# Interleaving the mLSTM head's score, memory-query, memory-update and denominator matmuls with the two output-gate projection tiles, with matching reordering on ScalarE and VectorE

A Trainium2 kernel in raw Bass, reviewed for correctness before it was run.

## The reference

~~~python
import math
import jax, jax.numpy as jnp
from jax import lax
import numpy as np
D_MODEL = 2048
BATCH = 1
SEQ = 256
DEPTH = 1
DEC_BATCH = 8
DEC_SEQ = 4
PAST_LEN = 2048
PAGE_SIZE = 128
D_MIX = D_MODEL
D_MLSTM = D_MIX // 2
N_HEADS = 4
HEAD_DIM = D_MLSTM // N_HEADS
D_CONV = D_MIX - D_MLSTM
CONV_WIDTH = 31
D_FF = 5632
CHUNK = 64
EPS = 1e-6
FFN_RES = 0.5
D_IN = 4 * D_MLSTM + 2 * D_CONV + 2 * N_HEADS
kernel_name = "hymba_mlstm_conformerconv_macaron_step"
def rmsnorm(x, g):
    xf = x.astype(jnp.float32)
    y = xf * lax.rsqrt(jnp.mean(xf * xf, axis=-1, keepdims=True) + EPS)
    return (y * g.astype(jnp.float32)).astype(x.dtype)
def layernorm(x, g, b):
    xf = x.astype(jnp.float32)
    mu = jnp.mean(xf, axis=-1, keepdims=True)
    var = jnp.mean(jnp.square(xf - mu), axis=-1, keepdims=True)
    y = (xf - mu) * lax.rsqrt(var + EPS)
    return (y * g.astype(jnp.float32) + b.astype(jnp.float32)).astype(x.dtype)
def swiglu(x, w_gate, w_up, w_down):
    return (jax.nn.silu(x @ w_gate) * (x @ w_up)) @ w_down
def mlstm_chunkwise(q, k, v, ig, lf, C0, n0, m0):
    B, T, H, Dh = q.shape
    L = math.gcd(T, CHUNK)
    nc = T // L
    def to_chunks(a):
        return jnp.moveaxis(a.reshape((B, nc, L) + a.shape[2:]), 1, 0)
    mask = jnp.tril(jnp.ones((L, L), dtype=bool))
    def step(carry, inp):
        C, n, m = carry
        qc, kc, vc, igc, lfc = inp
        bt = jnp.cumsum(lfc, axis=1).transpose(0, 2, 1)
        it = igc.transpose(0, 2, 1)
        D = bt[..., :, None] - bt[..., None, :] + it[..., None, :]
        D = jnp.where(mask, D, -jnp.inf)
        inter = bt + m[..., None]
        m_t = jnp.maximum(inter, jnp.max(D, axis=-1))
        w_intra = jnp.exp(D - m_t[..., None])
        w_inter = jnp.exp(inter - m_t)
        s = jnp.einsum('blhd,bshd->bhls', qc, kc) * w_intra
        num = (jnp.einsum('bhls,bshd->blhd', s, vc)
               + jnp.einsum('blhd,bhde->blhe', qc, C) * w_inter.transpose(0, 2, 1)[..., None])
        den = jnp.sum(s, axis=-1) + jnp.einsum('blhd,bhd->bhl', qc, n) * w_inter
        denom = jnp.maximum(jnp.abs(den), jnp.exp(-m_t))
        h = num / denom.transpose(0, 2, 1)[..., None]
        m_new = m_t[..., -1]
        g_state = jnp.exp(bt[..., -1] + m - m_new)
        g_keys = jnp.exp(bt[..., -1:] - bt + it - m_new[..., None])
        C_new = g_state[..., None, None] * C + jnp.einsum('bhs,bshd,bshe->bhde', g_keys, kc, vc)
        n_new = g_state[..., None] * n + jnp.einsum('bhs,bshd->bhd', g_keys, kc)
        return (C_new, n_new, m_new), h
    xs = (to_chunks(q), to_chunks(k), to_chunks(v), to_chunks(ig), to_chunks(lf))
    (C, n, m), hs = lax.scan(step, (C0, n0, m0), xs)
    h = jnp.moveaxis(hs, 0, 1).reshape(B, T, H, Dh)
    return h, C, n, m
def conformer_conv(a, b, conv_state, w_dw, b_dw, g_ln, b_ln):
    u = a * jax.nn.sigmoid(b)
    up = jnp.concatenate([conv_state.astype(u.dtype), u], axis=1)
    y = lax.conv_general_dilated(up, w_dw[:, None, :].astype(u.dtype), window_strides=(1,),
                                 padding='VALID', dimension_numbers=('NWC', 'WIO', 'NWC'),
                                 feature_group_count=D_CONV) + b_dw
    y = jax.nn.silu(layernorm(y, g_ln, b_ln))
    return y, up[:, -(CONV_WIDTH - 1):, :]
def layer(x, C0, n0, m0, conv0, p):
    B, T, _ = x.shape
    x = x + FFN_RES * rmsnorm(swiglu(rmsnorm(x, p['g_ffn1_pre']), p['w_ffn1_gate'], p['w_ffn1_up'],
                                     p['w_ffn1_down']), p['g_ffn1_post'])
    h = rmsnorm(x, p['g_mix_pre'])
    proj = h @ p['w_in']
    sizes = [D_MLSTM] * 4 + [D_CONV] * 2 + [N_HEADS] * 2
    cuts = np.cumsum(sizes)[:-1].tolist()
    q, k, v, o, ga, gb, ig, fg = jnp.split(proj, cuts, axis=-1)
    f32 = jnp.float32
    qh = q.astype(f32).reshape(B, T, N_HEADS, HEAD_DIM)
    kh = k.astype(f32).reshape(B, T, N_HEADS, HEAD_DIM) * (HEAD_DIM ** -0.5)
    vh = v.astype(f32).reshape(B, T, N_HEADS, HEAD_DIM)
    i_pre = ig.astype(f32) + p['b_igate'].astype(f32)
    log_f = jax.nn.log_sigmoid(fg.astype(f32) + p['b_fgate'].astype(f32))
    hm, C, n, m = mlstm_chunkwise(qh, kh, vh, i_pre, log_f, C0.astype(f32), n0.astype(f32), m0.astype(f32))
    hm = (jax.nn.sigmoid(o.astype(f32)) * hm.reshape(B, T, D_MLSTM)).astype(x.dtype)
    hc, conv_new = conformer_conv(ga, gb, conv0, p['w_dw'], p['b_dw'], p['g_conv_ln'], p['b_conv_ln'])
    mix = jnp.concatenate([hm, hc.astype(x.dtype)], axis=-1) @ p['w_out']
    x = x + rmsnorm(mix, p['g_mix_post'])
    x = x + FFN_RES * rmsnorm(swiglu(rmsnorm(x, p['g_ffn2_pre']), p['w_ffn2_gate'], p['w_ffn2_up'],
                                     p['w_ffn2_down']), p['g_ffn2_post'])
    return x, C, n, m, conv_new
def setup_inputs(seed: int = 0) -> dict:
    key = jax.random.key(seed)
    ks = iter(jax.random.split(key, 40))
    nrm = lambda shape, s: jax.random.normal(next(ks), shape, jnp.float32) * s
    gain = lambda shape: 1.0 + nrm(shape, 0.05)
    Lr = DEPTH
    b_f = jnp.broadcast_to(jnp.linspace(3.0, 6.0, N_HEADS, dtype=jnp.float32), (Lr, N_HEADS)) + nrm((Lr, N_HEADS), 0.01)
    return {
        "x_prompt": nrm((BATCH, SEQ, D_MODEL), 1.0),
        "x_sample": nrm((DEC_BATCH, DEC_SEQ, D_MODEL), 1.0),
        "state_mlstm_C": nrm((Lr, DEC_BATCH, N_HEADS, HEAD_DIM, HEAD_DIM), 0.1),
        "state_mlstm_n": nrm((Lr, DEC_BATCH, N_HEADS, HEAD_DIM), 0.1),
        "state_mlstm_m": nrm((Lr, DEC_BATCH, N_HEADS), 1.0),
        "state_conv": nrm((Lr, DEC_BATCH, CONV_WIDTH - 1, D_CONV), 0.5),
        "g_ffn1_pre": gain((Lr, D_MODEL)),
        "w_ffn1_gate": nrm((Lr, D_MODEL, D_FF), D_MODEL ** -0.5),
        "w_ffn1_up": nrm((Lr, D_MODEL, D_FF), D_MODEL ** -0.5),
        "w_ffn1_down": nrm((Lr, D_FF, D_MODEL), D_FF ** -0.5),
        "g_ffn1_post": gain((Lr, D_MODEL)),
        "g_mix_pre": gain((Lr, D_MODEL)),
        "w_in": nrm((Lr, D_MODEL, D_IN), D_MODEL ** -0.5),
        "b_igate": nrm((Lr, N_HEADS), 0.1),
        "b_fgate": b_f,
        "w_dw": nrm((Lr, CONV_WIDTH, D_CONV), CONV_WIDTH ** -0.5),
        "b_dw": nrm((Lr, D_CONV), 0.02),
        "g_conv_ln": gain((Lr, D_CONV)),
        "b_conv_ln": nrm((Lr, D_CONV), 0.02),
        "w_out": nrm((Lr, D_MIX, D_MODEL), D_MIX ** -0.5),
        "g_mix_post": gain((Lr, D_MODEL)),
        "g_ffn2_pre": gain((Lr, D_MODEL)),
        "w_ffn2_gate": nrm((Lr, D_MODEL, D_FF), D_MODEL ** -0.5),
        "w_ffn2_up": nrm((Lr, D_MODEL, D_FF), D_MODEL ** -0.5),
        "w_ffn2_down": nrm((Lr, D_FF, D_MODEL), D_FF ** -0.5),
        "g_ffn2_post": gain((Lr, D_MODEL)),
    }
def reference(x_prompt, x_sample, state_mlstm_C, state_mlstm_n, state_mlstm_m, state_conv,
              g_ffn1_pre, w_ffn1_gate, w_ffn1_up, w_ffn1_down, g_ffn1_post,
              g_mix_pre, w_in, b_igate, b_fgate, w_dw, b_dw, g_conv_ln, b_conv_ln, w_out, g_mix_post,
              g_ffn2_pre, w_ffn2_gate, w_ffn2_up, w_ffn2_down, g_ffn2_post):
    sdt = state_mlstm_C.dtype
    Bp = x_prompt.shape[0]
    xp, xs = x_prompt, x_sample
    Cp_l, np_l, mp_l, cp_l = [], [], [], []
    Cs_l, ns_l, ms_l, cs_l = [], [], [], []
    for l in range(DEPTH):
        p = {
            'g_ffn1_pre': g_ffn1_pre[l], 'w_ffn1_gate': w_ffn1_gate[l], 'w_ffn1_up': w_ffn1_up[l],
            'w_ffn1_down': w_ffn1_down[l], 'g_ffn1_post': g_ffn1_post[l],
            'g_mix_pre': g_mix_pre[l], 'w_in': w_in[l], 'b_igate': b_igate[l], 'b_fgate': b_fgate[l],
            'w_dw': w_dw[l], 'b_dw': b_dw[l], 'g_conv_ln': g_conv_ln[l], 'b_conv_ln': b_conv_ln[l],
            'w_out': w_out[l], 'g_mix_post': g_mix_post[l],
            'g_ffn2_pre': g_ffn2_pre[l], 'w_ffn2_gate': w_ffn2_gate[l], 'w_ffn2_up': w_ffn2_up[l],
            'w_ffn2_down': w_ffn2_down[l], 'g_ffn2_post': g_ffn2_post[l],
        }
        C0 = jnp.zeros((Bp, N_HEADS, HEAD_DIM, HEAD_DIM), jnp.float32)
        n0 = jnp.zeros((Bp, N_HEADS, HEAD_DIM), jnp.float32)
        m0 = jnp.zeros((Bp, N_HEADS), jnp.float32)
        conv0 = jnp.zeros((Bp, CONV_WIDTH - 1, D_CONV), xp.dtype)
        xp, Cp, npp, mp, cp = layer(xp, C0, n0, m0, conv0, p)
        xs, Cs, ns, ms, cs = layer(xs, state_mlstm_C[l], state_mlstm_n[l], state_mlstm_m[l], state_conv[l], p)
        Cp_l.append(Cp.astype(sdt)); np_l.append(npp.astype(sdt)); mp_l.append(mp.astype(sdt)); cp_l.append(cp.astype(sdt))
        Cs_l.append(Cs.astype(sdt)); ns_l.append(ns.astype(sdt)); ms_l.append(ms.astype(sdt)); cs_l.append(cs.astype(sdt))
    return (xp, xs,
            jnp.stack(Cp_l), jnp.stack(np_l), jnp.stack(mp_l), jnp.stack(cp_l),
            jnp.stack(Cs_l), jnp.stack(ns_l), jnp.stack(ms_l), jnp.stack(cs_l))
_drawn_inputs = setup_inputs
def setup_inputs(seed=0):
    import zlib
    import numpy as np
    out = dict(_drawn_inputs(seed))
    spreads = {}
    factors = {'b_dw': 3.473, 'b_conv_ln': 7.614, 'g_ffn2_post': 3.455}
    for name, (base, spread) in spreads.items():
        noise = np.random.default_rng([zlib.crc32(name.encode()), seed]).standard_normal(out[name].shape)
        drawn = base * np.exp(spread * noise) if base else spread * noise
        out[name] = __import__('jax').numpy.asarray(drawn.astype(out[name].dtype))
    for name, factor in factors.items():
        out[name] = (out[name] * factor).astype(out[name].dtype)
    return out
~~~

## The kernel before

This version passed the check below.

Parts that the change does not touch are left out, as marked.

~~~python
from contextlib import ExitStack
import concourse.bass as bass
import concourse.mybir as mybir
import numpy as np
F32 = mybir.dt.float32
F32R = mybir.dt.float32r
ALU = mybir.AluOpType
ACT = mybir.ActivationFunctionType
AX_X = mybir.AxisListType.X
P = 128
D_MODEL = 2048
D_FF = 5632
SEQ = 256
NB, NT = 8, 4
NS = NB * NT
TOK = SEQ + NS
H, DH = 4, 256
DC = DH // P
D_MLSTM = H * DH
D_CONV = D_MODEL - D_MLSTM
TAPS = 31
HIST = TAPS - 1
EPS = 1e-6
XC = D_MODEL // P
CC = D_CONV // P
CH = 8
SLOTS = 4
PIECE = CH * P
FF_HALVES = (24, 20)
HEAD_TILES = 12
LOOK = 3
UP_PIECES = [2 * n * XC // CH for n in FF_HALVES]
DOWN_PIECES = [XC * n // CH for n in FF_HALVES]
FFN_PIECES = sum(UP_PIECES) + sum(DOWN_PIECES)
FFN_TILES = sum(2 * n + XC for n in FF_HALVES)
GATE_P, GATE_T = FFN_PIECES, FFN_TILES
HEAD_P, HEAD_T = GATE_P + XC // CH, GATE_T + 1
OUT_P, OUT_T = HEAD_P + H * HEAD_TILES * XC // CH, HEAD_T + H * HEAD_TILES
FFN2_P, FFN2_T = OUT_P + XC * XC // CH, OUT_T + XC
PIECES = FFN2_P + FFN_PIECES
GAINS = ("g_ffn1_pre", "g_ffn1_post", "g_mix_pre", "g_mix_post", "g_ffn2_pre", "g_ffn2_post")
V_TAP = len(GAINS) * XC
V_BDW = V_TAP + CC * TAPS
V_GLN = V_BDW + CC
V_BLN = V_GLN + CC
VEC = V_BLN + CC
R_BM, R_EM, R_GK, R_WI, ROWS = 0, TOK, 2 * TOK, 3 * TOK, 3 * TOK + NS
PADT = 1 + SEQ + NB * (1 + NT)
UP_W = HIST + SEQ + NB * (HIST + NT)
NEW_C = HIST * (1 + NB)
# ... lines 51 to 64 left out
def hybrid_layer_kernel(nc, stream, x_in, vecs, gate_vec, c_in, n_in, conv_in,
                        y_out, cp_out, np_out, cs_out, ns_out, m_out, conv_out):
    with ExitStack() as ctx:
        def sb(name, shape, dt=F32):
            return ctx.enter_context(nc.sbuf_tensor(name, shape, dt))
        def sem(name):
            return ctx.enter_context(nc.semaphore(name))
# ... lines 72 to 105 left out
        C = place("C", [P, NB, DC, DH])
# ... lines 107 to 111 left out
        mrun = place("mrun", [H, PADT], F32, c_at + 5 * pad_bytes)
        cpr = place("cpr", [P, DC, DH])
        rows = place("rows", [H, ROWS])
        rowc = place("rowc", [H, TOK])
        bc = place("bc", [P, ROWS])
        vtok = place("vtok", [P, 2, DH])
        ktg = place("ktg", [P, 2, DH])
        vs = place("vs", [NS, DH])
        ksm = place("ksm", [NS, NB, DH])
        wt = place("wt", [P, SEQ + P + NS])
        st = place("st", [P, SEQ + P + NS])
        upad = place("upad", [P, 2, UP_W])
        hist = place("hist", [P, 2, NB * HIST])
# ... lines 125 to 133 left out
        gv = place("gv", [H, 2 + NB])
        n0 = place("n0", [P, H, DC, NB])
        nns = place("nns", [P, H, DC, NB])
        nnp = place("nnp", [P, H, DC])
        nred = place("nred", [P, DC, NB])
        qwn = place("qwn", [P, DC, NS])
        qct = place("qct", [NS, DH])
        mout = place("mout", [H, 1 + NB])
        assert arena[0] <= nc.sbuf_usable_end, (arena, nc.sbuf_usable_end)
        print('FREE', nc.sbuf_usable_end-arena[0])
        sq8 = qkvo[:, :, :, :].rearrange("p a b t -> p (a b) t")
        sg8 = C[:, :, :, :].rearrange("p b c e -> p (b c e)")[:, 0:CC * TOK].rearrange("p (c t) -> p c t", c=CC)
        bank = [ctx.enter_context(nc.psum_tensor(f"bank{i}", [P, 512], F32)) for i in range(8)]
        landed = [sem(f"piece_landed{s}") for s in range(SLOTS)]
        x_landed = [sem(f"x_landed{c}") for c in range(4)]
        vec_landed, small_landed = sem("vec_landed"), sem("small_landed")
        hi_ready = sem("hi_ready")
        lo_ready = [sem("lo_ready_even"), sem("lo_ready_odd")]
        piece_done = sem("piece_done")
        tile_evicted = sem("tile_evicted")
        consts_ready = sem("consts_ready")
# ... lines 155 to 167 left out
        newc_ready, conv_done, ysum_added = sem("newc_ready"), sem("conv_done"), sem("ysum_added")
        w_exp, w_ready = sem("w_exp"), sem("w_ready")
        tr_done, tr_evicted, gkm_ready, qw_ready, den_ready = (
            sem("tr_done"), sem("tr_evicted"), sem("gkm_ready"), sem("qw_ready"), sem("den_ready"))
        qc_done, qc_evicted, cu_done, cu_evicted = (sem("qc_done"), sem("qc_evicted"), sem("cu_done"),
                                                    sem("cu_evicted"))
        sc_done, st_ready, num_done, hm_num = sem("sc_done"), sem("st_ready"), sem("num_done"), sem("hm_num")
        osig_ready, hm_ready, hm_hi, mix_ready, kg_ready, kg_read = (
            sem("osig_ready"), sem("hm_ready"), sem("hm_hi"), sem("mix_ready"), sem("kg_ready"), sem("kg_read"))
# ... lines 177 to 225 left out
        def _(pe):
            def tile_start(T, per, i):
                if i is not None or T >= 4:
                    pe.wait_ge(tile_evicted, at(T - 3, per, i))
            def piece_start(g, per, i):
                pe.wait_ge(lo_ready[g % 2], at(g // 2 + 1, per // 2, i))
            def multiply(T, g, j, k, mov_hi, mov_lo, first, last):
                out = bank[T % 4][:, 0:TOK]
                wh = whi[:, g % SLOTS, j * P:(j + 1) * P]
                wl = wlo[:, g % SLOTS, j * P:(j + 1) * P]
                pe.matmul(out, wh, mov_hi[:, k, :], start=first, stop=False)
                pe.matmul(out, wh, mov_lo[:, k, :], start=False, stop=False)
                return pe.matmul(out, wl, mov_hi[:, k, :], start=False, stop=last)
            def project(T, g, tper, gper, i, x_from=None):
                tile_start(T, tper, i)
                for n in range(XC // CH):
                    piece_start(g + n, gper, i)
                    for j in range(CH):
                        k = n * CH + j
                        if x_from is not None:
                            pe.wait_ge(x_ready, x_from + k + 1)
                        last = multiply(T, g + n, j, k, xh, xl, k == 0, k == XC - 1)
                    last.then_inc(piece_done, 1)
            def column_sums(n, out, src):
                pe.matmul(out, ones[:, :], src, start=True, stop=True).then_inc(norm_sum, 1)
            def down(T, g, per_tile, tiles, n_chunks, tper, gper, i, h_from):
                for f in range(tiles * n_chunks):
                    t, k = divmod(f, n_chunks)
                    if k == 0:
                        tile_start(T + t, tper, i)
                    if f % CH == 0:
                        piece_start(g + f // CH, gper, i)
                        pe.wait_ge(h_ready, h_from + min(n_chunks, k + CH))
                    last = multiply(T + t, g + f // CH, f % CH, k, hh, hl, k == 0, k == n_chunks - 1)
                    if f % CH == CH - 1:
                        last.then_inc(piece_done, 1)
            def ffn(g, T, h_from, x_from, norm_at):
                for half, n in enumerate(FF_HALVES):
                    start = 0
                    if half == 0:
                        for q in range(4):
                            project(T + q, g + 2 * q, 0, 0, None, x_from if q == 0 else None)
                            if q == 0:
                                pe.wait_ge(ssq_added, norm_at)
                                column_sums(0, bank[4][:, 0:TOK], ssq[:, :])
                        start = 1
                    with pe.Fori(start, n // 2) as i:
                        for q in range(4):
                            project(T + q, g + 2 * q, 4, 8, i)
                    T, g = T + 2 * n, g + UP_PIECES[half]
                    tiles = 4 if half == 0 else 8
                    with pe.Fori(0, XC // tiles) as i:
                        down(T, g, 0, tiles, n, tiles, tiles * n // CH, i, h_from)
                    T, g, h_from = T + XC, g + DOWN_PIECES[half], h_from + n
                return g, T
# ... lines 281 to 287 left out
            def broadcast_rows(h):
                pe.wait_ge(args_ready, 1)
                pe.wait_ge(rows_ready, 4)
                pe.wait_ge(sel_ready, at(1, 1, h))
                pe.wait_ge(tile_evicted, at(HEAD_T + 1, HEAD_TILES, h))
                pe.wait_ge(norm_var, 3)
                half = ROWS // 2
                pe.matmul(bank[5][:, 0:half], sel[:, :], rows[:, 0:half], start=True, stop=True).then_inc(rowsT_done, 1)
                pe.matmul(bank[6][:, 0:half], sel[:, :], rows[:, half:ROWS], start=True, stop=True).then_inc(rowsT_done, 1)
                I4 = ident[0:H, 0:H]
                for t in range(2):
# ... lines 299 to 302 left out
            def to_token_major(h):
                pe.wait_ge(tile_evicted, at(HEAD_T + 8, HEAD_TILES, h))
                for j, src in enumerate((2, 1)):
                    for c in range(DC):
                        mm = pe.transpose(bank[7][0:NS, (2 * j + c) * P:(2 * j + c + 1) * P],
                                          qkvo[:, src, c, SEQ:TOK], ident[:, :])
                mm.then_inc(tr_done, 1)
                pe.wait_ge(bc_ready, at(2, 2, h))
                for b, src in ((5, 2), (6, 1)):
                    for t in range(2):
                        for c in range(DC):
                            mm = pe.transpose(bank[b][:, (2 * t + c) * P:(2 * t + c + 1) * P],
                                              qkvo[:, src, c, t * P:(t + 1) * P], ident[:, :])
                    mm.then_inc(tr_done, 1)
            def query_memory(h):
                pe.wait_ge(c_landed, at(16, 16, h))
                pe.wait_ge(qw_ready, at(1, 1, h))
                pe.wait_ge(tr_evicted, at(2, 2, h))
                for b in range(NB):
                    for c in range(DC):
                        mm = pe.matmul(bank[7][0:NS, 0:DH], qm[c][:, b * NS:(b + 1) * NS], C[:, b, c, :],
                                       start=(b + c == 0), stop=(b + c == NB + DC - 2))
                mm.then_inc(qc_done, 1)
            def update_memory(h):
                for b in range(NB + 1):
                    if b >= 2:
                        pe.wait_ge(cu_evicted, at(b - 1, NB + 1, h))
                    out = bank[5 + b % 2]
                    for c in range(DC):
                        if b < NB:
                            mm = pe.matmul(out[:, c * DH:(c + 1) * DH], ksm[:, b, c * P:(c + 1) * P], vs[:, :],
                                           start=True, stop=True)
                        else:
                            for t in range(2):
                                mm = pe.matmul(out[:, c * DH:(c + 1) * DH], ktg[:, t, c * P:(c + 1) * P],
                                               vtok[:, t, :], start=(t == 0), stop=(t == 1))
                    mm.then_inc(cu_done, 1)
            def scores(h):
                pe.wait_ge(col_ready, at(1, 1, h))
                k, q = qkvo[:, 1, :, :], qkvo[:, 0, :, :]
                for lo, n, s, m, l in ((0, SEQ, 0, P, 0), (SEQ, P, P, P, P), (SEQ + P, NS, SEQ, NS, SEQ)):
                    for c in range(DC):
                        mm = pe.matmul(bank[4][0:m, lo:lo + n], k[:, c, s:s + m], q[:, c, l:l + n],
                                       start=(c == 0), stop=(c == DC - 1))
                mm.then_inc(sc_done, 1)
            def attend(h):
                pe.wait_ge(st_ready, at(1, 1, h))
                pe.wait_ge(qc_evicted, at(1, 1, h))
                out = bank[7]
                pe.matmul(out[:, 0:SEQ], ones[:, :], st[:, 0:SEQ], start=True, stop=False, skip_group_check=True)
                pe.matmul(out[:, P:SEQ], ones[:, :], st[:, SEQ:SEQ + P], start=False, stop=True, skip_group_check=True)
                pe.matmul(out[:, SEQ:TOK], ones[0:NS, :], st[0:NS, SEQ + P:SEQ + P + NS],
                          start=False, stop=False, skip_group_check=True)
                for c in range(DC):
                    mm = pe.matmul(out[:, SEQ:TOK], ones[:, :], qwn[:, c, :], start=False, stop=(c == DC - 1),
                                   skip_group_check=True)
                mm.then_inc(num_done, 1)
                pe.wait_ge(cu_evicted, at(NB + 1, NB + 1, h))
                for e in range(DC):
                    out = bank[5 + e]
                    pe.matmul(out[:, 0:SEQ], vtok[:, 0, e * P:(e + 1) * P], st[:, 0:SEQ], start=True, stop=False,
                              skip_group_check=True)
                    pe.matmul(out[:, P:SEQ], vtok[:, 1, e * P:(e + 1) * P], st[:, SEQ:SEQ + P], start=False,
                              stop=True, skip_group_check=True)
                    pe.matmul(out[:, SEQ:TOK], vs[:, e * P:(e + 1) * P], st[0:NS, SEQ + P:SEQ + P + NS],
                              start=False, stop=False, skip_group_check=True)
                    pe.matmul(out[:, SEQ:TOK], qct[:, e * P:(e + 1) * P], ident[0:NS, 0:NS],
                              start=False, stop=True, skip_group_check=True).then_inc(num_done, 1)
            with pe.Fori(0, H) as h:
                for q in range(HEAD_TILES):
                    project(HEAD_T + q, HEAD_P + 2 * q, HEAD_TILES, 2 * HEAD_TILES, h)
                    if q == 4:
                        broadcast_rows(h)
                    if q == 8:
                        to_token_major(h)
                    if q == 10:
                        query_memory(h)
                        update_memory(h)
                        scores(h)
                    if q == 11:
                        attend(h)
            def out_half(T, g, q, lo, i, conv_from=None):
                piece_start(g, 8, i)
                for j in range(CH):
                    if lo:
                        if conv_from is not None:
                            pe.wait_ge(conv_ready, conv_from + j + 1)
                        last = multiply_conv(T, g, j)
                    else:
                        last = multiply(T, g, j, j, mh, ml, j == 0, False)
                last.then_inc(piece_done, 1)
            def multiply_conv(T, g, j):
                out = bank[T % 4][:, 0:TOK]
# ... lines 396 to 398 left out
                pe.matmul(out, wh, xh[:, CC + j, :], start=False, stop=False)
                return pe.matmul(out, wl, xh[:, j, :], start=False, stop=(j == CH - 1))
            pe.wait_ge(ysum_added, 2 * H)
            pe.wait_ge(st_ready, H)
            pe.matmul(bank[4][:, 0:TOK], ones[:, :], ysum, start=True, stop=True).then_inc(ln_sum, 1)
            pe.wait_ge(mix_ready, 2 * H)
            for q in range(4):
                tile_start(OUT_T + q, 0, None)
                out_half(OUT_T + q, OUT_P + q, q, False, None)
                if q == 0:
                    pe.wait_ge(hm_num, 2 * H)
                    for c in range(CC):
                        pe.wait_ge(ln_sq, c + 1)
                        mm = pe.matmul(bank[5][:, 0:TOK], ones[:, :], sq8[:, c, :], start=(c == 0), stop=(c == CC - 1))
                    mm.then_inc(ln_sqsum, 1)
            for q in range(4):
                out_half(OUT_T + q, OUT_P + 4 + q, q, True, None, 0 if q == 0 else None)
# ... lines 416 to 427 left out
        def _(act):
            def split_hi(g, per=0, i=None):
# ... lines 430 to 432 left out
                if g >= SLOTS or i is not None:
                    act.wait_ge(piece_done, at(g - 3, per, i))
                act.activation(whi[:, g % SLOTS, :], raw[:, g % SLOTS, :], ACT.Copy).then_inc(hi_ready, 1)
            def square(src, n):
# ... lines 437 to 517 left out
            with act.Fori(0, H) as h:
                for q in range(HEAD_TILES):
                    split_hi(HEAD_P + 2 * q + 3, 2 * HEAD_TILES, h)
                    split_hi(HEAD_P + 2 * q + 4, 2 * HEAD_TILES, h)
                    if q == 0:
                        act.wait_ge(hi_ready, at(HEAD_P + 5, 2 * HEAD_TILES, h))
                        act.dma_start(hist[:, :, :], conv_in[h]).then_inc(hist_landed, 16)
                    if q in (1, 3):
                        act.wait_ge(tile_evicted, at(HEAD_T + q + 1, HEAD_TILES, h))
                        act.activation(scr[:, 2, :], scr[:, 1, :], ACT.Sigmoid).then_inc(sigb_ready, 1)
                    if q == 1:
# ... lines 529 to 539 left out
                    if q == 3:
                        act.dma_start(C[:, :, :, :], c_in[h]).then_inc(c_landed, 16)
                    if q == 4:
                        act.wait_ge(newc_ready, at(2, 2, h))
# ... lines 544 to 549 left out
                    if q == 5:
                        act.wait_ge(bc_ready, at(2, 2, h))
                        act.wait_ge(col_ready, at(1, 1, h))
                        act.activation(wt[:, 0:SEQ], bc[:, R_BM:R_BM + SEQ], ACT.Exp, bias=colc[:, 0:1])
                        act.activation(wt[:, SEQ:SEQ + P], bc[:, R_BM + P:R_BM + SEQ], ACT.Exp, bias=colc[:, 1:2])
                        act.activation(wt[0:NS, SEQ + P:SEQ + P + NS], bc[0:NS, R_BM + SEQ:R_BM + TOK], ACT.Exp,
                                       bias=cols[:, 0:1]).then_inc(w_exp, 1)
                    if q == 8:
                        act.wait_ge(tr_done, at(1, 3, h))
                        act.activation(vs[:, :], bank[7][0:NS, 0:DH], ACT.Copy)
                        act.wait_ge(gkm_ready, at(1, 1, h))
                        for b in range(NB):
                            last = act.activation(ksm[:, b, :], bank[7][0:NS, DH:2 * DH], ACT.Copy,
                                                  scale=gkm[:, b:b + 1])
                        last.then_inc(tr_evicted, 1)
                    if q == 9:
                        act.wait_ge(tr_done, at(3, 3, h))
                        act.activation(vtok[:, :, :].rearrange("p t e -> p (t e)"), bank[5][:, :], ACT.Copy)
                        for t in range(2):
                            last = act.activation(ktg[:, t, :], bank[6][:, t * DH:(t + 1) * DH], ACT.Copy,
                                                  scale=colc[:, 2 + t:3 + t])
                        last.then_inc(tr_evicted, 1)
                    if q in (10, 11):
                        o = q - 10
                        act.wait_ge(tile_evicted, at(HEAD_T + q + 1, HEAD_TILES, h))
                        act.activation(qkvo[:, 3, o, :], scr[:, o, :], ACT.Sigmoid).then_inc(osig_ready, 1)
                    if q == 10:
                        act.wait_ge(qc_done, at(1, 1, h))
                        act.activation(qct[:, :], bank[7][0:NS, 0:DH], ACT.Copy).then_inc(qc_evicted, 1)
                    if q == 11:
                        act.wait_ge(num_done, at(1, 3, h))
                        act.activation(scr[:, 2, :], bank[7][:, 0:TOK], ACT.Abs).then_inc(den_ready, 1)
                        for e in range(DC):
                            act.wait_ge(hm_ready, at(e + 1, 2, h))
                            act.activation(mh[:, h * DC + e, :], scr[:, 4 + e, :], ACT.Copy).then_inc(hm_hi, 1)
                        act.wait_ge(cu_evicted, at(NB + 1, NB + 1, h))
                        act.dma_start(cs_out[h], C[:, :, :, :]).then_inc(stored, 16)
                        act.dma_start(cp_out[h], cpr[:, :, :]).then_inc(stored, 16)
            split_hi(OUT_P + 3)
            for c in range(CC):
                act.wait_ge(ln_cent, c + 1)
# ... lines 591 to 605 left out
            def out_body(i, i0):
                for p in range(8):
                    if i is not None or p >= 4:
                        split_hi(OUT_P + p + LOOK + 8 * i0, 8, i)
                    if p >= 4:
# ... lines 611 to 623 left out
        def _(dve):
# ... lines 625 to 643 left out
            def residual(post, pre, n_x, n_new):
                for c in range(XC + 1):
# ... lines 646 to 649 left out
                    if c and pre:
                        x_lo(pre, c - 1, n_x)
            def evict_scaled(T, tper, i, out, k=None):
                src = bank[T % 4][:, 0:TOK]
                if k is None:
# ... lines 655 to 658 left out
                ins.then_inc(tile_evicted, 1)
                dve.wait_ge(tile_evicted, at(T + 1, tper, i))
            def ffn(g, T, f_from, norm_at):
                for half, n in enumerate(FF_HALVES):
                    def body(i, first):
                        for jj in range(2):
                            f = f_from + jj
                            split_lo(g + 4 * jj + 4, 8, i)
                            dve.wait_ge(piece_done, at(g + 4 * jj + 2, 8, i))
                            if first and jj == 0:
                                norm_factor(norm_at, rstd)
                            evict_scaled(T + 2 * jj, 4, i, scr[:, jj, :])
                            split_lo(g + 4 * jj + 6, 8, i)
                            dve.wait_ge(piece_done, at(g + 4 * jj + 4, 8, i))
                            evict_scaled(T + 2 * jj + 1, 4, i, scr[:, 3, :])
                            dve.wait_ge(gated, at(f + 1, 2, i))
# ... lines 675 to 695 left out
            def down_body(g, T, tiles, n, per, i, half, d0):
                t = 0
                for p in range(per):
                    split_lo(g + p + LOOK, per, i)
                    if (p + 1) * CH >= (t + 1) * n:
                        dve.wait_ge(piece_done, at(g + p + 1, per, i))
                        out = y[:, at(d0 + t, tiles, i), :]
                        src = bank[(T + t) % 4][:, 0:TOK]
# ... lines 704 to 718 left out
            split_lo(GATE_P + 4)
            dve.wait_ge(piece_done, GATE_P + 2)
            g_in, g_f, g_az, g_e, g_ln, g_lf, g_arg = (scr[0:H, k, :] for k in range(7))
            gates = bank[GATE_T % 4]
# ... lines 723 to 744 left out
            for k in range(2):
                dve.tensor_tensor(compact(rows[:, R_BM:R_BM + TOK], k), padded(bsum, k), padded(mrun, k), ALU.subtract)
                last = dve.tensor_tensor(compact(rowc[:, :], k), padded(igp, k), padded(bsum, k), ALU.subtract)
            link(last)
            dve.tensor_scalar(g_arg[:, 0:SEQ], rowc[:, 0:SEQ], rows[:, SEQ - 1:SEQ], None, ALU.add)
            bm_dec = compact(rows[:, R_BM:R_BM + TOK], 1)
# ... lines 751 to 758 left out
            def conv_taps(j, a, b):
                acc_p = scr[:, 3, 0:SEQ]
                acc_d = scr[:, 3, SEQ:TOK].rearrange("p (b t) -> p b t", b=NB)
                for k in range(a, b):
                    w = wcur[:, j, k:k + 1]
                    if k == 0:
                        dve.tensor_scalar(acc_p, up_prompt(j, SEQ), w, bcur[:, j:j + 1], ALU.mult, ALU.add)
                        ins = dve.tensor_scalar(acc_d, up_dec(j, NT), w, bcur[:, j:j + 1], ALU.mult, ALU.add)
                    else:
                        dve.scalar_tensor_tensor(out=acc_p, in0=up_prompt(j, SEQ, k), scalar=w, in1=acc_p,
                                                 op0=ALU.mult, op1=ALU.add)
                        ins = dve.scalar_tensor_tensor(out=acc_d, in0=up_dec(j, NT, k), scalar=w, in1=acc_d,
                                                       op0=ALU.mult, op1=ALU.add)
                    link(ins)
            HEAD_LINKS = 67
            with dve.Fori(0, H) as h:
                chain.enter(h, HEAD_LINKS)
                k_, v_ = qkvo[:, 1, :, :], qkvo[:, 2, :, :]
                for q in range(HEAD_TILES):
                    split_lo(HEAD_P + 2 * q + 4, 2 * HEAD_TILES, h)
                    dve.wait_ge(piece_done, at(HEAD_P + 2 * q + 2, 2 * HEAD_TILES, h))
                    T = HEAD_T + q
                    if q == 0:
                        evict_scaled(T, HEAD_TILES, h, scr[:, 0, :])
                        dve.tensor_copy(wcur[:, :, :].rearrange("p c t -> p (c t)"),
                                        vec[:, bass.ds(h * (2 * TAPS) + V_TAP, 2 * TAPS)])
                        dve.tensor_copy(bcur[:, :], vec[:, bass.ds(h * 2 + V_BDW, 2)])
                        dve.tensor_scalar(sel[:, :], ones[0:H, :], ident[0:H, bass.ds(h, 1)], None,
                                          ALU.mult).then_inc(sel_ready, 1)
                        dve.wait_ge(sel_ready, at(1, 1, h))
                    elif q == 1:
                        evict_scaled(T, HEAD_TILES, h, scr[:, 1, :])
                    elif q == 2:
                        dve.wait_ge(u_ready, at(1, 2, h))
                        evict_scaled(T, HEAD_TILES, h, scr[:, 0, :])
                        conv_taps(0, 0, 8)
                    elif q == 3:
                        evict_scaled(T, HEAD_TILES, h, scr[:, 1, :])
                        conv_taps(0, 8, 16)
                    elif q in (4, 5):
                        evict_scaled(T, HEAD_TILES, h, k_[:, q - 4, :], DH ** -0.5)
                        conv_taps(0, 16 + 8 * (q - 4), min(24 + 8 * (q - 4), TAPS))
                        if q == 4:
# ... lines 802 to 808 left out
                            dve.tensor_scalar(gkm[:, :], mask[:, :], cols[:, 1:2], None, ALU.mult)\
                                .then_inc(gkm_ready, 1)
                        else:
                            dve.tensor_copy(yc[:, h * 2, :], scr[:, 3, :]).then_inc(conv_done, 1)
                            dve.wait_ge(conv_done, at(1, 2, h))
                    elif q in (6, 7):
                        evict_scaled(T, HEAD_TILES, h, v_[:, q - 6, :])
                        dve.wait_ge(u_ready, at(2, 2, h))
                        conv_taps(1, 8 * (q - 6), 8 * (q - 5))
                    elif q in (8, 9):
                        evict_scaled(T, HEAD_TILES, h, qkvo[:, 0, q - 8, :])
                        if q == 8:
                            conv_taps(1, 16, 20)
                        else:
                            dve.wait_ge(bc_ready, at(2, 2, h))
                            wi = bc[:, R_WI:ROWS].rearrange("p (b t) -> p b t", b=NB)
                            for c in range(DC):
                                last = dve.tensor_tensor(
                                    qw[c], qkvo[:, 0, c, SEQ:TOK].rearrange("p (b t) -> p b t", b=NB), wi, ALU.mult)
                            link(last)
                            for c in range(DC):
                                last = dve.tensor_tensor(
                                    qwn[:, c, :].rearrange("p (b t) -> p b t", b=NB),
                                    qw[c],
                                    n0[:, bass.ds(h, 1), c, :].rearrange("p o b -> p b o").broadcast_to([P, NB, NT]),
                                    ALU.mult)
                            last.then_inc(qw_ready, 1)
                            conv_taps(1, 20, 26)
                    elif q == 10:
                        evict_scaled(T, HEAD_TILES, h, scr[:, 0, :])
                        for b in range(NB + 1):
                            dve.wait_ge(cu_done, at(b + 1, NB + 1, h))
                            src = bank[5 + b % 2][:, :]
                            if b < NB:
                                Cb = C[:, b, :, :].rearrange("p c e -> p (c e)")
                                g_st = bc[:, R_WI + b * NT + NT - 1:R_WI + (b + 1) * NT]
                                dve.scalar_tensor_tensor(out=Cb, in0=Cb, scalar=g_st, in1=src, op0=ALU.mult,
                                                         op1=ALU.add).then_inc(cu_evicted, 1)
                            else:
                                dve.wait_ge(stored, at(48, 48, h))
                                dve.tensor_copy(cpr[:, :, :].rearrange("p c e -> p (c e)"), src)\
                                   .then_inc(cu_evicted, 1)
                        dve.wait_ge(sc_done, at(1, 1, h))
                        dve.wait_ge(w_ready, at(1, 1, h))
                        n = SEQ + P
                        dve.tensor_tensor(st[:, 0:n], bank[4][:, 0:n], wt[:, 0:n], ALU.mult)
                        dve.tensor_tensor(st[0:NS, n:n + NS], bank[4][0:NS, n:n + NS], wt[0:NS, n:n + NS],
                                          ALU.mult).then_inc(st_ready, 1)
                        conv_taps(1, 26, TAPS)
                        dve.tensor_copy(yc[:, h * 2 + 1, :], scr[:, 3, :]).then_inc(conv_done, 1)
                        dve.wait_ge(conv_done, at(2, 2, h))
                    else:
                        evict_scaled(T, HEAD_TILES, h, scr[:, 1, :])
                        dve.wait_ge(kg_ready, at(1, 1, h))
                        dve.tensor_reduce(nnp[:, bass.ds(h, 1), :].rearrange("p o c -> p (o c)"),
                                          scr[:, 5:7, 0:SEQ], AX_X, ALU.add)
                        link(dve.tensor_reduce(nred[:, :, :].rearrange("p c b -> p (c b)"),
                                               scr[:, 5:7, SEQ:TOK].rearrange("p c (b t) -> p c b t", b=NB), AX_X,
                                               ALU.add))
                        g_st = bc[:, R_WI:ROWS].rearrange("p (b t) -> p b t", b=NB)[:, :, NT - 1:NT]
                        for c in range(DC):
                            last = dve.tensor_tensor(scr[:, 3, c * NB:(c + 1) * NB],
                                                     n0[:, bass.ds(h, 1), c, :].rearrange("p o b -> p (o b)"),
                                                     g_st.rearrange("p b t -> p (b t)"), ALU.mult)
                        link(last)
                        dve.tensor_tensor(nns[:, bass.ds(h, 1), :, :].rearrange("p o c b -> p (o c b)"),
                                          scr[:, 3, 0:DC * NB], nred[:, :, :].rearrange("p c b -> p (c b)"), ALU.add)\
                           .then_inc(nn_ready, 1)
                        dve.wait_ge(nn_ready, at(1, 1, h))
                        dve.wait_ge(den_ready, at(1, 1, h))
                        link(dve.tensor_tensor(scr[:, 2, :], scr[:, 2, :], bc[:, R_EM:R_EM + TOK], ALU.max))
                        link(dve.reciprocal(scr[:, 2, :], scr[:, 2, :]))
                        for e in range(DC):
                            dve.wait_ge(num_done, at(e + 2, 3, h))
                            dve.tensor_tensor(scr[:, 4 + e, :], bank[5 + e][:, 0:TOK], scr[:, 2, :], ALU.mult)\
                                .then_inc(hm_num, 1)
                        for e in range(DC):
                            dve.wait_ge(hm_hi, at(e + 1, 2, h))
                            dve.tensor_tensor(ml[:, h * DC + e, :], scr[:, 4 + e, :],
                                              mh[:, h * DC + e, :].bitcast(F32), ALU.subtract).then_inc(mix_ready, 1)
            chain.leave(H)
            dve.wait_ge(ln_sum, 1)
# ... lines 891 to 909 left out
            def out_body(i):
                for p in range(8):
                    if i is not None or p >= 4:
                        split_lo(OUT_P + p + LOOK, 8, i)
                    if p >= 4:
                        t = p - 4
                        dve.wait_ge(piece_done, at(OUT_P + p + 1, 8, i))
                        dve.tensor_copy(y[:, at(t, 4, i), :], bank[(OUT_T + t) % 4][:, 0:TOK]).then_inc(tile_evicted, 1)
            dve.wait_ge(stored, 32 + 48 * H)
# ... lines 919 to 928 left out
        def _(pool):
# ... lines 930 to 1008 left out
            with pool.Fori(0, H) as h:
                for q in range(HEAD_TILES):
# ... lines 1011 to 1020 left out
                    if q == 6:
                        pool.wait_ge(w_exp, at(1, 1, h))
                        pool.wait_ge(tile_evicted, at(HEAD_T + 6, HEAD_TILES, h))
                        pool.wait_ge(bc_ready, at(2, 2, h))
                        pool.tensor_tensor(scr[:, 5, :], qkvo[:, 1, 0, :], bc[:, R_GK:R_GK + TOK], ALU.mult)
# ... lines 1026 to 1034 left out
                        pool.affine_select(out=dec, in_=dec, compare_op=ALU.is_ge, fill=0.0, base=0,
                                           pattern=[[-NT, NB], [0, NT]], channel_multiplier=1).then_inc(w_ready, 1)
                    if q in (6, 10):
                        j = 0 if q == 6 else 1
# ... lines 1039 to 1085 left out
def kernel(**inputs):
# ... lines 1087 to 1126 left out
    args = {k: nc.dram_tensor(k, v.shape, F32, kind="ExternalInput").ap() for k, v in arrays.items()}
    args |= {k: nc.dram_tensor(k, s, F32, kind="ExternalOutput").ap() for k, s in outs.items()}
# ... lines 1129 to 1142 left out
~~~

## The change

The change hides the short per-head mLSTM matmuls and their evictions behind the long weight-streaming projections of tiles 10 and 11. `project` gains a `between` callback that runs after each k-chunk. The first output-gate tile carries the scores and the eight memory-query steps, and the second carries the nine memory-update steps and the denominator sums. ScalarE and VectorE are reordered to match: `st` is formed before the memory evictions, the n-state work moves into q == 10, and the denominator reciprocal runs before the last tile is evicted.

~~~diff
--- before.py
+++ after.py
@@ -139,9 +139,8 @@
         qwn = place("qwn", [P, DC, NS])
         qct = place("qct", [NS, DH])
         mout = place("mout", [H, 1 + NB])
         assert arena[0] <= nc.sbuf_usable_end, (arena, nc.sbuf_usable_end)
-        print('FREE', nc.sbuf_usable_end-arena[0])
         sq8 = qkvo[:, :, :, :].rearrange("p a b t -> p (a b) t")
         sg8 = C[:, :, :, :].rearrange("p b c e -> p (b c e)")[:, 0:CC * TOK].rearrange("p (c t) -> p c t", c=CC)
         bank = [ctx.enter_context(nc.psum_tensor(f"bank{i}", [P, 512], F32)) for i in range(8)]
         landed = [sem(f"piece_landed{s}") for s in range(SLOTS)]
@@ -235,18 +234,21 @@
                 wl = wlo[:, g % SLOTS, j * P:(j + 1) * P]
                 pe.matmul(out, wh, mov_hi[:, k, :], start=first, stop=False)
                 pe.matmul(out, wh, mov_lo[:, k, :], start=False, stop=False)
                 return pe.matmul(out, wl, mov_hi[:, k, :], start=False, stop=last)
-            def project(T, g, tper, gper, i, x_from=None):
+            def project(T, g, tper, gper, i, x_from=None, between=None):
                 tile_start(T, tper, i)
                 for n in range(XC // CH):
                     piece_start(g + n, gper, i)
                     for j in range(CH):
                         k = n * CH + j
                         if x_from is not None:
                             pe.wait_ge(x_ready, x_from + k + 1)
                         last = multiply(T, g + n, j, k, xh, xl, k == 0, k == XC - 1)
-                    last.then_inc(piece_done, 1)
+                        if j == CH - 1:
+                            last.then_inc(piece_done, 1)
+                        if between is not None:
+                            between(k)
             def column_sums(n, out, src):
                 pe.matmul(out, ones[:, :], src, start=True, stop=True).then_inc(norm_sum, 1)
             def down(T, g, per_tile, tiles, n_chunks, tper, gper, i, h_from):
                 for f in range(tiles * n_chunks):
@@ -313,40 +315,40 @@
                         for c in range(DC):
                             mm = pe.transpose(bank[b][:, (2 * t + c) * P:(2 * t + c + 1) * P],
                                               qkvo[:, src, c, t * P:(t + 1) * P], ident[:, :])
                     mm.then_inc(tr_done, 1)
-            def query_memory(h):
-                pe.wait_ge(c_landed, at(16, 16, h))
-                pe.wait_ge(qw_ready, at(1, 1, h))
-                pe.wait_ge(tr_evicted, at(2, 2, h))
-                for b in range(NB):
-                    for c in range(DC):
-                        mm = pe.matmul(bank[7][0:NS, 0:DH], qm[c][:, b * NS:(b + 1) * NS], C[:, b, c, :],
-                                       start=(b + c == 0), stop=(b + c == NB + DC - 2))
-                mm.then_inc(qc_done, 1)
-            def update_memory(h):
-                for b in range(NB + 1):
-                    if b >= 2:
-                        pe.wait_ge(cu_evicted, at(b - 1, NB + 1, h))
-                    out = bank[5 + b % 2]
-                    for c in range(DC):
-                        if b < NB:
-                            mm = pe.matmul(out[:, c * DH:(c + 1) * DH], ksm[:, b, c * P:(c + 1) * P], vs[:, :],
-                                           start=True, stop=True)
-                        else:
-                            for t in range(2):
-                                mm = pe.matmul(out[:, c * DH:(c + 1) * DH], ktg[:, t, c * P:(c + 1) * P],
-                                               vtok[:, t, :], start=(t == 0), stop=(t == 1))
-                    mm.then_inc(cu_done, 1)
+            def query_memory(h, b):
+                if b == 0:
+                    pe.wait_ge(c_landed, at(16, 16, h))
+                    pe.wait_ge(qw_ready, at(1, 1, h))
+                    pe.wait_ge(tr_evicted, at(2, 2, h))
+                for c in range(DC):
+                    mm = pe.matmul(bank[7][0:NS, 0:DH], qm[c][:, b * NS:(b + 1) * NS], C[:, b, c, :],
+                                   start=(b + c == 0), stop=(b + c == NB + DC - 2), skip_group_check=True)
+                if b == NB - 1:
+                    mm.then_inc(qc_done, 1)
+            def update_memory(h, b):
+                if b >= 2:
+                    pe.wait_ge(cu_evicted, at(b - 1, NB + 1, h))
+                out = bank[5 + b % 2]
+                for c in range(DC):
+                    if b < NB:
+                        mm = pe.matmul(out[:, c * DH:(c + 1) * DH], ksm[:, b, c * P:(c + 1) * P], vs[:, :],
+                                       start=True, stop=True)
+                    else:
+                        for t in range(2):
+                            mm = pe.matmul(out[:, c * DH:(c + 1) * DH], ktg[:, t, c * P:(c + 1) * P],
+                                           vtok[:, t, :], start=(t == 0), stop=(t == 1))
+                mm.then_inc(cu_done, 1)
             def scores(h):
                 pe.wait_ge(col_ready, at(1, 1, h))
                 k, q = qkvo[:, 1, :, :], qkvo[:, 0, :, :]
                 for lo, n, s, m, l in ((0, SEQ, 0, P, 0), (SEQ, P, P, P, P), (SEQ + P, NS, SEQ, NS, SEQ)):
                     for c in range(DC):
                         mm = pe.matmul(bank[4][0:m, lo:lo + n], k[:, c, s:s + m], q[:, c, l:l + n],
                                        start=(c == 0), stop=(c == DC - 1))
                 mm.then_inc(sc_done, 1)
-            def attend(h):
+            def denominators(h):
                 pe.wait_ge(st_ready, at(1, 1, h))
                 pe.wait_ge(qc_evicted, at(1, 1, h))
                 out = bank[7]
                 pe.matmul(out[:, 0:SEQ], ones[:, :], st[:, 0:SEQ], start=True, stop=False, skip_group_check=True)
@@ -356,8 +358,9 @@
                 for c in range(DC):
                     mm = pe.matmul(out[:, SEQ:TOK], ones[:, :], qwn[:, c, :], start=False, stop=(c == DC - 1),
                                    skip_group_check=True)
                 mm.then_inc(num_done, 1)
+            def attend(h):
                 pe.wait_ge(cu_evicted, at(NB + 1, NB + 1, h))
                 for e in range(DC):
                     out = bank[5 + e]
                     pe.matmul(out[:, 0:SEQ], vtok[:, 0, e * P:(e + 1) * P], st[:, 0:SEQ], start=True, stop=False,
@@ -368,18 +371,25 @@
                               start=False, stop=False, skip_group_check=True)
                     pe.matmul(out[:, SEQ:TOK], qct[:, e * P:(e + 1) * P], ident[0:NS, 0:NS],
                               start=False, stop=True, skip_group_check=True).then_inc(num_done, 1)
             with pe.Fori(0, H) as h:
+                def in_first_o(k):
+                    if k == CH - 1:
+                        scores(h)
+                    elif k >= CH:
+                        query_memory(h, k - CH)
+                def in_second_o(k):
+                    if k <= NB:
+                        update_memory(h, k)
+                    elif k == NB + 3:
+                        denominators(h)
                 for q in range(HEAD_TILES):
-                    project(HEAD_T + q, HEAD_P + 2 * q, HEAD_TILES, 2 * HEAD_TILES, h)
+                    project(HEAD_T + q, HEAD_P + 2 * q, HEAD_TILES, 2 * HEAD_TILES, h,
+                            between=in_first_o if q == 10 else in_second_o if q == 11 else None)
                     if q == 4:
                         broadcast_rows(h)
                     if q == 8:
                         to_token_major(h)
-                    if q == 10:
-                        query_memory(h)
-                        update_memory(h)
-                        scores(h)
                     if q == 11:
                         attend(h)
             def out_half(T, g, q, lo, i, conv_from=None):
                 piece_start(g, 8, i)
@@ -568,18 +578,19 @@
                         for t in range(2):
                             last = act.activation(ktg[:, t, :], bank[6][:, t * DH:(t + 1) * DH], ACT.Copy,
                                                   scale=colc[:, 2 + t:3 + t])
                         last.then_inc(tr_evicted, 1)
+                    if q == 11:
+                        act.wait_ge(num_done, at(1, 3, h))
+                        act.activation(scr[:, 2, :], bank[7][:, 0:TOK], ACT.Abs).then_inc(den_ready, 1)
                     if q in (10, 11):
                         o = q - 10
                         act.wait_ge(tile_evicted, at(HEAD_T + q + 1, HEAD_TILES, h))
                         act.activation(qkvo[:, 3, o, :], scr[:, o, :], ACT.Sigmoid).then_inc(osig_ready, 1)
                     if q == 10:
                         act.wait_ge(qc_done, at(1, 1, h))
                         act.activation(qct[:, :], bank[7][0:NS, 0:DH], ACT.Copy).then_inc(qc_evicted, 1)
                     if q == 11:
-                        act.wait_ge(num_done, at(1, 3, h))
-                        act.activation(scr[:, 2, :], bank[7][:, 0:TOK], ACT.Abs).then_inc(den_ready, 1)
                         for e in range(DC):
                             act.wait_ge(hm_ready, at(e + 1, 2, h))
                             act.activation(mh[:, h * DC + e, :], scr[:, 4 + e, :], ACT.Copy).then_inc(hm_hi, 1)
                         act.wait_ge(cu_evicted, at(NB + 1, NB + 1, h))
@@ -775,9 +786,10 @@
                 chain.enter(h, HEAD_LINKS)
                 k_, v_ = qkvo[:, 1, :, :], qkvo[:, 2, :, :]
                 for q in range(HEAD_TILES):
                     split_lo(HEAD_P + 2 * q + 4, 2 * HEAD_TILES, h)
-                    dve.wait_ge(piece_done, at(HEAD_P + 2 * q + 2, 2 * HEAD_TILES, h))
+                    if q < 11:
+                        dve.wait_ge(piece_done, at(HEAD_P + 2 * q + 2, 2 * HEAD_TILES, h))
                     T = HEAD_T + q
                     if q == 0:
                         evict_scaled(T, HEAD_TILES, h, scr[:, 0, :])
                         dve.tensor_copy(wcur[:, :, :].rearrange("p c t -> p (c t)"),
@@ -835,8 +847,14 @@
                             last.then_inc(qw_ready, 1)
                             conv_taps(1, 20, 26)
                     elif q == 10:
                         evict_scaled(T, HEAD_TILES, h, scr[:, 0, :])
+                        dve.wait_ge(sc_done, at(1, 1, h))
+                        dve.wait_ge(w_ready, at(1, 1, h))
+                        n = SEQ + P
+                        dve.tensor_tensor(st[:, 0:n], bank[4][:, 0:n], wt[:, 0:n], ALU.mult)
+                        dve.tensor_tensor(st[0:NS, n:n + NS], bank[4][0:NS, n:n + NS], wt[0:NS, n:n + NS],
+                                          ALU.mult).then_inc(st_ready, 1)
                         for b in range(NB + 1):
                             dve.wait_ge(cu_done, at(b + 1, NB + 1, h))
                             src = bank[5 + b % 2][:, :]
                             if b < NB:
@@ -847,19 +865,11 @@
                             else:
                                 dve.wait_ge(stored, at(48, 48, h))
                                 dve.tensor_copy(cpr[:, :, :].rearrange("p c e -> p (c e)"), src)\
                                    .then_inc(cu_evicted, 1)
-                        dve.wait_ge(sc_done, at(1, 1, h))
-                        dve.wait_ge(w_ready, at(1, 1, h))
-                        n = SEQ + P
-                        dve.tensor_tensor(st[:, 0:n], bank[4][:, 0:n], wt[:, 0:n], ALU.mult)
-                        dve.tensor_tensor(st[0:NS, n:n + NS], bank[4][0:NS, n:n + NS], wt[0:NS, n:n + NS],
-                                          ALU.mult).then_inc(st_ready, 1)
                         conv_taps(1, 26, TAPS)
                         dve.tensor_copy(yc[:, h * 2 + 1, :], scr[:, 3, :]).then_inc(conv_done, 1)
                         dve.wait_ge(conv_done, at(2, 2, h))
-                    else:
-                        evict_scaled(T, HEAD_TILES, h, scr[:, 1, :])
                         dve.wait_ge(kg_ready, at(1, 1, h))
                         dve.tensor_reduce(nnp[:, bass.ds(h, 1), :].rearrange("p o c -> p (o c)"),
                                           scr[:, 5:7, 0:SEQ], AX_X, ALU.add)
                         link(dve.tensor_reduce(nred[:, :, :].rearrange("p c b -> p (c b)"),
@@ -874,11 +884,14 @@
                         dve.tensor_tensor(nns[:, bass.ds(h, 1), :, :].rearrange("p o c b -> p (o c b)"),
                                           scr[:, 3, 0:DC * NB], nred[:, :, :].rearrange("p c b -> p (c b)"), ALU.add)\
                            .then_inc(nn_ready, 1)
                         dve.wait_ge(nn_ready, at(1, 1, h))
+                    else:
                         dve.wait_ge(den_ready, at(1, 1, h))
                         link(dve.tensor_tensor(scr[:, 2, :], scr[:, 2, :], bc[:, R_EM:R_EM + TOK], ALU.max))
                         link(dve.reciprocal(scr[:, 2, :], scr[:, 2, :]))
+                        dve.wait_ge(piece_done, at(HEAD_P + 2 * q + 2, 2 * HEAD_TILES, h))
+                        evict_scaled(T, HEAD_TILES, h, scr[:, 1, :])
                         for e in range(DC):
                             dve.wait_ge(num_done, at(e + 2, 3, h))
                             dve.tensor_tensor(scr[:, 4 + e, :], bank[5 + e][:, 0:TOK], scr[:, 2, :], ALU.mult)\
                                 .then_inc(hm_num, 1)
~~~

## The check

The check is the build for the chip, then a run in the instruction-level simulator with its race detector on. The run must end, and the outputs must be finite and agree with the reference within bounds. The ways it can end:

A. it passes
B. a data race: two accesses to the same memory (SBUF, PSUM or DRAM) that nothing orders, a PSUM bank conflict among them
C. a semaphore race: a wait that different increments can meet, or an increment or clear that is not ordered with a wait and can change what the wait sees
D. deadlock or hang: instructions wait on each other for ever, whether the build finds the cycle, the simulator stops, or the run times out
E. NaN or inf turns up in an output or on the way
F. wrong values: finite, but they differ from the reference by more than the check allows
G. a read of memory that was never written or still holds another tile's data, or an access out of bounds
H. the build refuses the kernel: no space, an operand or instruction that the hardware rules do not allow, or a check of the builder such as low-precision accumulation
I. the chip stops the program with an error

## The review, before the run

Notation: tile q of a head uses pieces 2q and 2q+1 (relative to `HEAD_P`). `tile_evicted >= HEAD_T + n` means tiles 0..n-1 have been evicted.

**Scores operands (least trusted).** `scores(h)` reads k = `qkvo[:, 1]` and q = `qkvo[:, 0]`. VectorE writes the q halves in `evict_scaled(T, HEAD_TILES, h, qkvo[:, 0, q - 8, :])` at tiles 8 and 9.

Before the change, `scores` ran after `query_memory`. That function waits `qw_ready`, which VectorE raises at q == 9 after both evictions. Now `if k == CH - 1: scores(h)` fires at k = 7 of tile 10, one step before `query_memory(h, 0)` performs the `qw_ready` wait.

Among the PE waits that precede the new position are:
- `tile_start` for tile 10: `tile_evicted >= HEAD_T + 7`, so tiles up to 6.
- `to_token_major`: `HEAD_T + 8`, so tiles up to 7.
- `piece_start` for piece 20. `HEAD_P` = 266 is even, and VectorE splits piece 2q+4 at the top of iteration q. Piece 20 is therefore ready at the start of VectorE's q = 8, before that tile's eviction.
- `col_ready >= 1 + h`. ScalarE waits for this at q == 5, before it splits pieces 15 to 17. Tile 8's eviction needs pieces 16 and 17, so `col_ready` must come before the evictions of tiles 8 and 9.

None of these covers `tile_evicted >= HEAD_T + 10`. The second `piece_start` (piece 21) comes after the callback.

Piece 19 does not help either, because tile 9 itself needs it. PE's `piece_done` from tile 9 releases the VectorE eviction, but nothing returns to PE before the scores matmuls.

The Trainium skill page "Trainium Architecture — The Big Picture" says engines run separate streams ordered only by semaphores. The VectorE write and the PE read of `qkvo[:, 0]` are therefore unordered in every head. The 24 projection matmuls of piece 20 probably give VectorE time to finish, so values may come out right, but a detector that follows semaphore ordering should object.

**Deadlock.** Query step 0 needs VectorE q = 9, which needs hi piece 22. That needs `piece_done >= HEAD_P + 19`, already met. VectorE's memory loop at q = 10 needs PE tile 11, whose piece 22 was split at VectorE q = 9. Piece 23 is the odd piece, apparently split by GpSimd at its q = 10. ScalarE's earlier `num_done` wait needs `st_ready`, now raised before the memory loop, and `qc_evicted` from its own q = 10. No cycle found.

**Semaphore counts per head.**
- `piece_done` is still one per piece.
- `cu_done` and `cu_evicted` are 9 each.
- `num_done` is 1 + 2 = 3.
- `qc_done`, `sc_done` and `den_ready` are one each.
- The links moved from q = 11 to q = 10 keep `HEAD_LINKS` at 67.

**PSUM.** Projections use banks 0–3 and the inserted work uses banks 4–7.
- Bank 7: `tr_evicted`, then `qc_done`/`qc_evicted`, then `num_done`.
- Banks 5 and 6: `cu_evicted >= b - 1` protects reuse, and the final 9 protects `attend`.
- Bank 4: `col_ready` going in, `sc_done` coming out.
- An open projection group while other banks are written is safe; `out_half` already leaves four banks open. The query group's start and stop conditions are unchanged.

**SBUF reuse.**
- `C` is updated only after `cu_done`, which follows all query reads on PE.
- `scr[:, 3]` is reused after `conv_done`.
- `scr[:, 5]` is overwritten after the linked reductions.
- ScalarE's Abs into `scr[:, 2]` no longer follows the tile-11 eviction. `num_done` follows `st_ready`, which follows VectorE's `u_ready` wait, so earlier users are finished.
- The `scr[:, 1]` eviction still precedes its sigmoid through `tile_evicted`.

**Numerics and shapes.** The arithmetic is unchanged. The callback ranges are right: 8 query steps at k = 8..15, 9 update steps at k = 0..8, and denominators at k = 11.

Chances: A 11%, B 81%, C 2%, D 2%, E 1%, F 1%, G 1%, H 1%, I 0%.

Forecast: B.

## The result

The version failed with a data race.

~~~text
RaceCondition: Single-core race (core 0)
READ(qkvo_55) without proper synchronization with prior op WRITE(qkvo_55) which is DVE instruction #557, but this READ is only synchronized with DVE instructions through #556.
Prior Instruction I-7392 : DVE TensorTensor wait:S[piece_done]>=R[DVE_tmp_7389] out=[dt.float32@qkvo_55_set:[[2304, 128], [1, 288]]] in=[dt.float32@bank1_set:[[512, 128], [1, 288]], dt.float32@rstd_set:[[288, 128], [1, 288]]] op=AluOpType.mult  update:S[tile_evicted]++1
Current Instruction I-2455 :  PE Matmult wait:S[col_ready]>=R[PE_tmp_2116] out=[dt.float32@bank4_set:[[512, 128], [1, 256]]] in=[dt.float32@qkvo_55_set:[[2304, 128], [1, 256]], dt.float32@qkvo_55_set+576:[[2304, 128], [1, 128]]] start_tensor_calc=True stop_tensor_calc=False tile_size=(128, 128) tile_position=(0, 0) 
~~~

## The repair

A later version passed the same check. Against the failing version:

~~~diff
--- before.py
+++ after.py
@@ -335,18 +335,19 @@
                         mm = pe.matmul(out[:, c * DH:(c + 1) * DH], ksm[:, b, c * P:(c + 1) * P], vs[:, :],
                                        start=True, stop=True)
                     else:
                         for t in range(2):
                             mm = pe.matmul(out[:, c * DH:(c + 1) * DH], ktg[:, t, c * P:(c + 1) * P],
                                            vtok[:, t, :], start=(t == 0), stop=(t == 1))
                 mm.then_inc(cu_done, 1)
             def scores(h):
                 pe.wait_ge(col_ready, at(1, 1, h))
+                pe.wait_ge(tile_evicted, at(HEAD_T + 10, HEAD_TILES, h))
                 k, q = qkvo[:, 1, :, :], qkvo[:, 0, :, :]
                 for lo, n, s, m, l in ((0, SEQ, 0, P, 0), (SEQ, P, P, P, P), (SEQ + P, NS, SEQ, NS, SEQ)):
                     for c in range(DC):
                         mm = pe.matmul(bank[4][0:m, lo:lo + n], k[:, c, s:s + m], q[:, c, l:l + n],
                                        start=(c == 0), stop=(c == DC - 1))
                 mm.then_inc(sc_done, 1)
             def denominators(h):
                 pe.wait_ge(st_ready, at(1, 1, h))
                 pe.wait_ge(qc_evicted, at(1, 1, h))
~~~

## Why

**The fault.** `scores(h)` was moved ahead of the waits that had ordered its query operand. It reads `qkvo[:, 0, :, :]` as the moving operand. VectorE writes that memory at tiles 8 and 9 with `evict_scaled(T, HEAD_TILES, h, qkvo[:, 0, q - 8, :])`.

Before the change, `scores(h)` ran after `query_memory(h)`, which does `pe.wait_ge(qw_ready, at(1, 1, h))`. VectorE raises `qw_ready` at q == 9, later in its stream than both evictions, so that wait also covered `scores`. The `cu_evicted` waits of `update_memory(h)`, which also ran before `scores(h)`, reach later still, into VectorE's q == 10. The change calls `scores(h)` at `if k == CH - 1`, that is k = 7 of tile 10. `query_memory(h, 0)`, which holds the `qw_ready` wait, first runs at k = 8.

**What PE had waited for at k = 7 of tile 10:**
- `tile_start` gives `tile_evicted >= HEAD_T + 7` within the head, which covers tiles 0 to 6.
- `to_token_major` gives `HEAD_T + 8`, which adds tile 7.
- `piece_start` for piece 20 waits for `split_lo(HEAD_P + 2 * q + 4, ...)` at VectorE's q = 8. That line stands before the eviction of tile 8.
- `col_ready` is the only wait inside `scores` itself. VectorE reaches the evictions of tiles 8 and 9 after it, and it says nothing about them.

**Matching the message.** A `qkvo` row holds 4 × 2 × 288 = 2304 elements. Offset 0 is therefore `qkvo[:, 0, 0, :]`, and offset 576 is `qkvo[:, 1, 0, :]`. The reader writes 256 columns of `bank4` with start set and stop clear, which is the first matmul of `scores` (c = 0).

The writer fills 288 elements at offset 0 from `bank1`. `FFN_TILES` is 120, so `HEAD_T` is 121, and tile 8 has T = 129, with 129 % 4 = 1. `HEAD_TILES` is 12, so the bank is the same in every head. The writer is the eviction of tile 8.

PE is ordered after VectorE instruction #556, and the eviction is #557. That fits #556 being the split of piece 20. This is an inference, because the body of `split_lo` is left out.

The c = 1 matmuls read `qkvo[:, 0, 1, :]`, which tile 9 writes. That pair was just as unordered, but the detector stopped at the first one.

**The repair.** It is one line in `scores`: `pe.wait_ge(tile_evicted, at(HEAD_T + 10, HEAD_TILES, h))`. Within the head, that count is reached only once tiles 0 to 9 are evicted, and the evictions themselves raise the semaphore (`update:S[tile_evicted]++1`). Both query halves are therefore written before PE reads them, and both key halves (tiles 4 and 5) are covered too.

This is a cure and not a silencing, because the reader now waits on the completion of the very writes it depends on. It adds no cycle: those evictions wait for pieces up to 19, whose matmuls PE has already issued, and the repaired version ran to its end.

Every other line of the change stayed as it was and passed. The `between` callback, the split `query_memory` and `update_memory`, `denominators`, and the reordering on ScalarE and VectorE needed no edit.

Placing `scores` after `query_memory(h, 0)` should also restore the order (not run).

**Not settled.** The message shows missing synchronisation. It does not say whether the failing run read wrong values, or how long the new wait holds PE.

## On a chip

Yes, it could do harm: the skill page "Trainium Architecture — The Big Picture" says that engines run in parallel, joined only by semaphores, and that unsynchronised access to the same memory is a real hazard. If VectorE were late, the score matmuls would multiply old `qkvo[:, 0]` data and give wrong scores. How often that would happen is not shown; the 24 projection matmuls of piece 20 run between the end of tile 9 and the read.

## The review in hindsight

The forecast and the cause were right. The deciding step was to ask what had protected each operand of `scores` before the move, and to find the `qw_ready` wait inside another function, `query_memory`. The review then listed the nearest waits PE passes by k = 7 of tile 10 and found that "None of these covers `tile_evicted >= HEAD_T + 10`", which is the very count the repair waits for.

It also put the last covered VectorE work at the split of piece 20, "before that tile's eviction". The message's #556 against #557 fits that.

One remark has no support: that the matmuls of piece 20 "probably give VectorE time to finish". No timing was shown, and VectorE also has conv taps and another split to do before it evicts tile 9.

## What to carry to other kernels

When a block of instructions moves earlier, list every operand it reads and find the wait that covered each one before the move. That wait may sit in a neighbouring function that used to run first, as `qw_ready` in `query_memory` covered the query operand of `scores`. Then compute how far the waits that remain reach in the writer's stream, because a semaphore raised one instruction before the write does not cover it. Give the moved block its own wait on a semaphore that the last of those writes raises on completion.
